# A change to a kernel

A Trainium2 kernel in raw Bass. Each change is traced through the code before it is run; then its result is given, and at the end why.

## The inputs

From the reference program:

~~~python
D_MODEL = 1024
BATCH = 1
SEQ = 256
DEPTH = 2
HEAD_DIM = 64
MOBA_HEADS = (D_MODEL // 2) // HEAD_DIM
MOBA_WIDTH = MOBA_HEADS * HEAD_DIM
DIFF_HEADS = (D_MODEL // 2) // (2 * HEAD_DIM)
DIFF_V_DIM = 2 * HEAD_DIM
DIFF_WIDTH = DIFF_HEADS * DIFF_V_DIM
MIX_WIDTH = MOBA_WIDTH + DIFF_WIDTH
IN_WIDTH = 3 * MOBA_WIDTH + 3 * DIFF_WIDTH
MOBA_BLOCK = 256
MOBA_TOPK = 3
MOBA_Q_CHUNK = 64
DENSE_Q_BLOCK = 128
ROPE_THETA = 500000.0
ROPE_DIM = HEAD_DIM // 4
D_FF = -(-(8 * D_MODEL) // (3 * 256)) * 256
N_MOD = 6
EPS = 1e-6
N_MEM = 256
D_MIX = D_MODEL
SB_HEADS = 8
SB_HEAD_DIM = (D_MIX // 2) // SB_HEADS
SB_WIDTH = SB_HEADS * SB_HEAD_DIM
SB_BLOCK = 128
RET_HEADS = 4
RET_HEAD_DIM = (D_MIX // 2) // RET_HEADS
RET_WIDTH = RET_HEADS * RET_HEAD_DIM
RET_CHUNK = 128
ROPE_BASE = 10000.0
IN_COLS = 3 * SB_WIDTH + 4 * RET_WIDTH
XA_HEADS = 4
XA_HEAD_DIM = D_MODEL // XA_HEADS
PEER_HEADS = 8
PEER_NKEYS = 128
PEER_N_EXPERTS = PEER_NKEYS * PEER_NKEYS
PEER_DQ = 256
def setup_inputs(seed=0):
    out = dict(first_inputs(seed))
    for name, value in second_inputs(seed + 1).items():
        if name != "x":
            out[name + "_2"] = value
    return out
def setup_inputs(seed=0):
    import zlib
    import numpy as np
    out = dict(_drawn_inputs(seed))
    spreads = {}
    factors = {'norm_mix': 3.203,
     'moba_q_norm': 5.181,
     'moba_k_norm': 5.237,
     'moba_out_norm': 3.075,
     'diff_q_norm': 4.977,
     'diff_k_norm': 4.772,
     'diff_subln': 3.96,
     'norm_ffn': 3.014,
     'mix_norm_2': 3.706,
     'sb_norm_2': 4.706,
     'ret_norm_2': 6.039,
     'xa_norm_2': 8.0,
     'mem_norm_2': 8.0,
     'peer_norm_2': 10.475,
     'final_norm_2': 31.993}
    for name, (base, spread) in spreads.items():
        noise = np.random.default_rng([zlib.crc32(name.encode()), seed]).standard_normal(out[name].shape)
        drawn = base * np.exp(spread * noise) if base else spread * noise
        out[name] = __import__('jax').numpy.asarray(drawn.astype(out[name].dtype))
    for name, factor in factors.items():
        out[name] = (out[name] * factor).astype(out[name].dtype)
    return out
~~~

## The kernel

This version passes the check below. Parts that the changes do not touch are left out, as marked.

~~~python
import math
from contextlib import ExitStack
import numpy as np
import concourse.bass as bass
from concourse import mybir
P = 128
F32 = mybir.dt.float32
F32R = mybir.dt.float32r
U32 = mybir.dt.uint32
I32 = mybir.dt.int32
ALU = mybir.AluOpType
ACT = mybir.ActivationFunctionType
X = mybir.AxisListType.X
S = 256
# ... lines 15 to 18 left out
UN = 2048
# ... lines 20 to 27 left out
class Queue:
    def __init__(self, sem):
        self.sem, self.items, self.n = sem, [], 0
    def add(self, fn, *after):
        self.n += 1
        self.items.append((flat(after), fn, self.sem, 1))
        return (self.sem, self.n)
    def dma(self, fn, done, count, *after):
        self.items.append((flat(after), fn, done, 16))
        return (done, count)
    def run(self, eng):
        seen = {}
        for waits, fn, sem, by in self.items:
            need = {}
            for s, v in waits:
                need[s] = max(v, need.get(s, 0))
            for s, v in need.items():
                if seen.get(s, 0) < v:
                    eng.wait_ge(s, v)
                    seen[s] = v
            if fn is not None:
                fn(eng).then_inc(sem, by)
def flat(x):
    if x is None:
        return []
    if isinstance(x, tuple) and len(x) == 2 and isinstance(x[1], int):
        return [x]
    return [t for y in x for t in flat(y)]
def program(nc, a, out):
    ctx = ExitStack()
    names = iter(range(10000))
    def sem():
        return ctx.enter_context(nc.semaphore(f"s{next(names)}"))
    base = 16512
    arena = ctx.enter_context(nc.sbuf_tensor("arena", [P, (229344 - base) // 4], F32))
    def at(name, off, n, dt):
        return nc.alloc_sbuf_tensor_at(name, [P, n], dt, offset=base + off)
    RAW = at("raw", 0, NRAW * UN, F32)
    HI = at("whi", 24576, NSP * UN, F32R)
# ... lines 67 to 73 stand in the diff
    MTH = at("mth", 73728 + 4 * 28672, 2048, F32R)
    MTL = at("mtl", 73728 + 4 * 30720, 2048, F32R)
    SM = at("small", 204800, 2000, F32)
    bank = [ctx.enter_context(nc.psum_tensor(f"bank{i}", [P, 512], F32)) for i in range(8)]
    bfree = [None] * 8
    PE, AC, VE, PO, SP = (Queue(sem()) for _ in range(5))
    rot_at = [0]
    def rot():
        rot_at[0] += 1
        return 4 + rot_at[0] % 4
    def ag(o, n):
        return AG[:, o:o + n]
    def loads(eng, dst, src, *after):
        return eng.dma(lambda e: e.dma_start(dst, src), sem(), 16, *after)
    IDN = SM[:, 0:128]
    IOTA = SM[:, 128:256]
    TI = SM[:, 256:512]
    TJ = SM[:, 512:768]
    TG = SM[:, 768:1024]
    COLS = SM[:, 1024:1152]
    CC = SM[:, 1152:1160]
    COND = SM[:, 1160:1168]
    MODC = SM[:, 1168:1232]
    NLAM = SM[:, 1232:1234]
    ONES = SM[:, 1240:1368]
    NHALF = SM[:, 1368:1400]
    ST = SM[:, 1400:1880]
    PID = SM[:, 1880:1882]
    t_const = loads(SP, SM[:, 0:256], a["const0"])
    t_cols = loads(SP, SM[:, 1024:1160], a["cols"])
    t_ones = [VE.add(lambda e: e.memset(ONES, 1.0)), VE.add(lambda e: e.memset(NHALF, -0.5))]
    def rstd(dst, ss, n, width, after):
        t = VE.add(lambda e: e.tensor_scalar(ss, ss, 1.0 / n, EPS, ALU.mult, ALU.add), after)
        return PO.add(lambda e: e.tensor_tensor(dst, ss, NHALF[:, 0:width], ALU.pow), t, t_ones)
# ... lines 108 to 138 left out
    rsem = [sem() for _ in range(NRAW)]
# ... lines 140 to 144 left out
    def raw(u):
        return RAW[:, (u % NRAW) * UN:(u % NRAW + 1) * UN]
    def fetch(u):
        if u < len(units):
            raw_tok[u] = SP.dma(lambda e: e.dma_start(raw(u), units[u][1]), rsem[u % NRAW], 16 * (u // NRAW + 1),
                                raw_free.get(u - NRAW))
# ... lines 151 to 153 left out
    BROW = AG[0:1, 26624:28672]
# ... lines 155 to 157 left out
    GR = [ag(2048 + 2048 * l, 2048) for l in range(DEPTH)]
    t_cond = AC.add(lambda e: e.activation(COND, CC, ACT.Silu), t_cols)
    def unit(u):
        kind = units[u]
        r = raw(u)
        if kind[0] == "w":
# ... lines 164 to 166 left out
            hi, lo = HI[:, s * UN:(s + 1) * UN], LO[:, s * UN:(s + 1) * UN]
            th = AC.add(lambda e: e.activation(hi, r, ACT.Copy), raw_tok[u], sp_done.get(k - NSP))
# ... lines 169 to 171 left out
        else:
            _, _, l, c, k = kind
# ... lines 174 to 189 left out
    def modfinish(l, c, t):
        cols = {0: [(0, 0), (1, 1)], 1: [(1, 2)], 2: [(0, 3)]}[c]
        reads = []
        for half, what in cols:
            b = rot()
            def f(e, half=half, b=b):
                for q in range(8):
                    m = e.matmul(bank[b][:, q:q + 1], MACC[:, half * 1024 + q * 128:half * 1024 + (q + 1) * 128],
                                 ONES[:, 0:1], start=True, stop=True)
                return m
            tp = PE.add(f, t, t_ones, bfree[b])
            reads.append(tp)
            dst = MODC[:, l * 32 + what * 8:l * 32 + what * 8 + 8]
            if what in (0, 2):
                te = VE.add(lambda e, dst=dst, b=b: e.tensor_copy(dst, bank[b][:, 0:8]), tp)
            else:
                g = COLS[:, l * 64 + (0 if what == 1 else 8):][:, 0:8]
                te = VE.add(lambda e, dst=dst, b=b, g=g: e.scalar_tensor_tensor(dst, bank[b][:, 0:8], 1.0, g, ALU.add,
# ... lines 208 to 210 left out
        if c:
            half = 0 if c == 1 else 1
            for q in range(2):
                b = rot()
                tp = PE.add(lambda e, q=q, b=b: e.matmul(bank[b][:, :], ONES,
                                                         MACC[:, half * 1024 + q * 512:half * 1024 + (q + 1) * 512],
                                                         start=True, stop=True), t, t_ones, bfree[b])
                reads.append(tp)
                dst = GR[l][:, (c - 1) * 1024 + q * 512:(c - 1) * 1024 + (q + 1) * 512]
                te = AC.add(lambda e, dst=dst, b=b: e.copy(dst, bank[b][:, :]), tp)
# ... lines 221 to 223 left out
    def run_jobs(force=False):
        while jobs and (force or jobs[0][0] <= n_used[0]):
            jobs.pop(0)[1]()
    def upto(k):
        while n_split[0] <= k and at_unit[0] < len(units):
            unit(at_unit[0])
            at_unit[0] += 1
    def take():
# ... lines 232 to 236 left out
        return k, HI[:, s * UN:(s + 1) * UN], LO[:, s * UN:(s + 1) * UN], sp_tok[k]
    def a_unit(b, H, L, after):
        k, hi, lo, t = take()
        hi, lo = (x.rearrange("p (k n) -> p k n", k=8) for x in (hi, lo))
        def f(e):
            for n in range(2):
                for q in range(8):
                    for i, (w, h) in enumerate(((hi, H), (lo, H), (hi, L))):
                        m = e.matmul(bank[b][:, n * 256:(n + 1) * 256], w[:, q, n * 128:(n + 1) * 128],
                                     h[:, q * 256:(q + 1) * 256], start=(q == 0 and i == 0), stop=(q == 7 and i == 2))
            return m
        sp_done[k] = PE.add(f, t, after, bfree[b])
        return sp_done[k]
    def b_unit(b2, H, L, half, after):
        k, hi, lo, t = take()
        hi, lo = (x.rearrange("p (k n) -> p k n", k=4) for x in (hi, lo))
        def f(e):
            for tt in range(2):
                for q in range(4):
                    o = (half * 4 + q) * 256 + tt * 128
                    for i, (w, h) in enumerate(((hi, H), (lo, H), (hi, L))):
                        m = e.matmul(bank[b2[tt]][:, :], h[:, o:o + 128], w[:, q, :],
                                     start=(half == 0 and q == 0 and i == 0), stop=(half == 1 and q == 3 and i == 2),
                                     skip_group_check=True)
            return m
        sp_done[k] = PE.add(f, t, after, [bfree[x] for x in b2] if half == 0 else None)
        return sp_done[k]
    def c_unit(H, L, o, first, last, after):
        k, hi, lo, t = take()
        hi, lo = (x.rearrange("p (k n) -> p k n", k=2) for x in (hi, lo))
        def f(e):
            for tt in range(2):
                for half in range(2):
                    for q in range(2):
                        p0 = o + q * 256 + tt * 128
                        for i, (w, h) in enumerate(((hi, H), (lo, H), (hi, L))):
                            m = e.matmul(bank[tt * 2 + half][:, :], h[:, p0:p0 + 128],
                                         w[:, q, half * 512:(half + 1) * 512], start=(first and q == 0 and i == 0),
                                         stop=(last and q == 1 and i == 2), skip_group_check=True)
            return m
        sp_done[k] = PE.add(f, t, after, bfree[0:4] if first else None)
        return sp_done[k]
    ht_free = [None]
    def split_ht(dh, dl, src, after):
        th = AC.add(lambda e: e.activation(dh, src, ACT.Copy), after)
        tl = VE.add(lambda e: e.tensor_tensor(dl, src, dh.bitcast(F32), ALU.subtract), th)
        return [th, tl]
    def turn_ht(src, scale, bias, H, L, tmp, after, free):
        toks = []
        for q in range(4):
            b = rot()
            def f(e, q=q, b=b):
                for k in range(2):
                    for tt in range(2):
                        m = e.transpose(bank[b][:, k * 256 + tt * 128:k * 256 + tt * 128 + 128],
                                        src[:, tt * 1024 + (2 * q + k) * 128:tt * 1024 + (2 * q + k + 1) * 128], IDN)
                return m
            tp = PE.add(f, after, t_const, bfree[b])
            te = []
            for k in range(2):
                c = 2 * q + k
                dst = tmp[:, c * 256:(c + 1) * 256]
# ... lines 299 to 303 left out
            sl = slice(q * 512, (q + 1) * 512)
# ... lines 305 to 315 left out
    def now():
        return [(q.sem, q.n) for q in (PE, AC, VE, PO) if q.n]
# ... lines 318 to 339 left out
    def softmax_rows(h, s_tok, b, spans, scale, pdst, st, free):
        toks, cols = [], [[ST[:, st + 3 * i + j:st + 3 * i + j + 1] for j in range(3)] for i in range(len(spans))]
        t = []
        for (c0, c1), (mx, nb, sm) in zip(spans, cols):
# ... lines 344 to 347 left out
        for (c0, c1), (mx, nb, sm) in zip(spans, cols):
            toks.append(AC.add(lambda e, c0=c0, c1=c1, nb=nb, sm=sm: e.activation(
                pdst[:, c0:c1], bank[b][:, c0:c1], ACT.Exp, bias=nb, scale=scale, accum_out=sm), t))
        bfree[b] = toks
        return toks
    XA = ag(0, 2048)
    ROWG = ag(8192, 512)
    CS = ag(8704, 64)
    MASK = ag(8768, 128)
    XN = ag(9216, 2048)
    TMP = ag(11264, 2048)
    PRQ = 13312
    PRV = 17408
    QKT = 19456
    PR = 23552
    PTR = 25088
    OO = 28672
# ... lines 365 to 377 left out
        tt_.append(VE.add(lambda e, t0=t0: e.tensor_scalar(W0[:, t0 * 16:t0 * 16 + 8], INV, POSF[:, t0:t0 + 1], None,
                                                           ALU.mult), t, t_mask))
        tt_.append(VE.add(lambda e, t0=t0: e.tensor_scalar(W0[:, t0 * 16 + 8:t0 * 16 + 16], INV, POSF[:, t0:t0 + 1],
                                                           None, ALU.mult), t, t_mask))
# ... lines 382 to 409 left out
        t_nlam.append(VE.add(lambda e, l=l, li=li: e.tensor_scalar(NLAM[:, l:l + 1], NLAM[:, l:l + 1], -li, None,
                                                                  ALU.add), tq))
        c0 = l * 64 + 16 + 4
        t_nlam.append(VE.add(lambda e, c0=c0, li=li: e.tensor_scalar(COLS[:, c0:c0 + 4], COLS[:, c0:c0 + 4], 1.0 - li,
                                                                    None, ALU.mult), t_cols))
    x_tok = [t_x]
    def mixer1(l):
        f0 = now()
        run_jobs_until((l, 1))
        toks = norm_ht(XA, XN, TMP, MODC[:, l * 32 + 8:l * 32 + 16], MODC[:, l * 32:l * 32 + 8], HTH, HTL, x_tok[0],
                       [ht_free[0], modtok[(l, 0)], modtok[(l, 1)]], f0)
        qk, vt = {}, {}
        for nb in range(6):
            bb = (rot(), rot())
            b_unit(bb, HTH, HTL, 0, toks)
            tg = b_unit(bb, HTH, HTL, 1, toks)
            for t in range(2):
                b = bb[t]
                if nb >= 4:
                    dst = ag(PRV + (nb - 4) * 1024 + t * 512, 512)
# ... lines 430 to 449 left out
                cs = CS[:, t * 32:(t + 1) * 32]
# ... lines 451 to 465 left out
    def turn_qk(nb, qk, f0):
        for t in range(2):
            b = (nb * 2 + t) % 4
            def f(e, b=b, t=t):
                for c in range(4):
                    m = e.transpose(bank[b][:, c * 128:(c + 1) * 128],
                                    ag(PRQ + nb * 1024 + t * 512 + c * 128, 128), IDN)
                return m
            tp = PE.add(f, qk[(nb, t)], bfree[b])
            dst = ag(QKT + nb * 1024, 1024).rearrange("p (c t n) -> p c t n", c=4, t=2)[:, :, t]
# ... lines 476 to 478 left out
    def attention1(l, qkt, vt, f0):
# ... lines 480 to 488 left out
            def f(e):
                e.matmul(bank[b][:, 0:128], qT(0), kT[:, 0:128], start=True, stop=False)
                e.matmul(bank[b][:, 0:128], IDN, MASK, start=False, stop=True)
                e.matmul(bank[b][:, 128:256], qT(1), kT[:, 0:128], start=True, stop=True)
                e.matmul(bank[b][:, 256:384], qT(1), kT[:, 128:256], start=True, stop=False)
                return e.matmul(bank[b][:, 256:384], IDN, MASK, start=False, stop=True)
# ... lines 495 to 498 left out
            def f(e):
                for i in range(3):
                    m = e.transpose(bank[b][:, i * 128:(i + 1) * 128], p[:, i * 128:(i + 1) * 128], IDN)
                return m
# ... lines 503 to 510 left out
            def f(e):
                e.matmul(bank[ob][:, c0:c0 + d], pt[:, 0:128], v(0), start=True, stop=True)
                e.matmul(bank[ob + 1][:, c0:c0 + d], pt[:, 128:256], v(0), start=True, stop=False)
                return e.matmul(bank[ob + 1][:, c0:c0 + d], pt[:, 256:384], v(1), start=False, stop=True)
# ... lines 515 to 522 left out
        for h in range(8):
            b, ts = scores(0, h)
# ... lines 525 to 533 left out
        for h in range(4):
            toks = []
            ps = []
            for m in range(2):
                b, ts = scores(2, 2 * h + m)
                p = ag(PR + ((2 * h + m) % 4) * 384, 384)
                ps.append(p)
                st = 88 + 6 * (2 * h + m)
                toks.append(softmax_rows(h, ts, b, spans, 0.125, p, st, [ring, f0]))
            st = 88 + 12 * h
# ... lines 544 to 580 left out
        toks = turn_ht(ag(OO, 2048), COLS[:, l * 64 + 16:l * 64 + 24], None, HTH, HTL, TMP, [res, t_nlam],
                       ht_free[0])
        for i in range(4):
            tg = c_unit(HTH, HTL, i * 512, i == 0, i == 3, toks)
        ht_free[0] = tg
        return tg
    def PE_last():
        return (PE.sem, PE.n)
    def run_jobs_until(key):
        while key not in modtok:
# ... lines 591 to 597 left out
    def ffn1(l, x_t):
        f0 = now()
        run_jobs_until((l, 3))
        toks = norm_ht(XA, XN, TMP, MODC[:, l * 32 + 24:l * 32 + 32], MODC[:, l * 32 + 16:l * 32 + 24], HTH, HTL, x_t,
# ... lines 602 to 606 left out
        for i in range(11):
            bg, bu = rot(), rot()
            tg = a_unit(bg, HTH, HTL, toks)
# ... lines 610 to 617 left out
            sl = slice((i % 2) * 512, (i % 2 + 1) * 512)
# ... lines 619 to 624 left out
    for l in range(DEPTH):
        tg = mixer1(l)
        run_jobs_until((l, "g", 0, 1))
        xt = add_y(GR[l][:, 0:1024], TMP, tg, [modtok[(l, "g", 0, q)] for q in range(2)])
        tg = ffn1(l, xt)
# ... lines 630 to 635 left out
    SBQ, SBK = 8960, 9984
    RQ, RK = 11008, 12032
# ... lines 638 to 641 left out
    KT, VM = 23296, 25344
    def gcols(l, i):
        return COLS[:, l * 64 + 24 + i * 8:l * 64 + 32 + i * 8]
    def mixer2(l):
        f0 = now()
        t_k2 = loads(SP, ag(CST, 2816), a["const2"], f0)
        toks = norm_ht(XA, XN2, TMP2, gcols(l, 0), None, HTH, HTL, x_tok[0], ht_free[0], f0)
        got = {}
        for i in range(4):
            b = rot()
            tg = a_unit(b, HTH, HTL, toks)
            dst = ag((SBQ, SBK)[i // 2] + (i % 2) * 512, 512)
# ... lines 654 to 657 left out
        def rows(base, name, func):
            bb = (rot(), rot())
            b_unit(bb, HTH, HTL, 0, toks)
            tg = b_unit(bb, HTH, HTL, 1, toks)
            for t in range(2):
                dst = ag(base + t * 512, 512)
# ... lines 664 to 671 left out
        for i in range(4):
            b = rot()
            tg = a_unit(b, HTH, HTL, toks)
            x1 = ag(RT + (i % 2) * 1024, 512)
            m2 = ag(RT + (i % 2) * 1024 + 512, 512)
            dst = ag((RQ, RK)[i // 2] + (i % 2) * 512, 512)
# ... lines 678 to 699 left out
        for h in range(8):
# ... lines 701 to 707 left out
            t4 = VE.add(lambda e, b=b, w=w, sp_=sp_: e.scalar_tensor_tensor(sp_, bank[b][:, 0:384], 0.0, w, ALU.max,
                                                                           ALU.add), t3, ring.get(h - 3), f0)
            bfree[b] = t4
            dv = sp_.rearrange("p (a n) -> p a n", a=3)[:, 0:3:2]
            t5 = PO.add(lambda e, dv=dv: e.affine_select(out=dv, in_=dv, compare_op=ALU.is_gt, fill=0.0, base=0,
                                                         pattern=[[0, 2], [1, 128]], channel_multiplier=-1), t4)
            def later(h=h, w=w, sp_=sp_, t5=t5):
                b = rot()
                def f(e):
                    for i in range(3):
                        o = slice(i * 128, (i + 1) * 128)
                        zs(e, b, h, i, False)
                        m = e.matmul(bank[b][:, o], TNEG, sp_[:, o], start=False, stop=i != 1)
                        if i == 1:
                            e.matmul(bank[b][:, o], ONEG, sp_[:, 256:384], start=False, stop=True)
                    return m
                ti = PE.add(f, t5, t_k2, bfree[b])
                ta = AC.add(lambda e: e.activation(w, bank[b][:, 0:384], ACT.Exp), ti)
                bfree[b] = ta
                av = w.rearrange("p (a n) -> p a n", a=3)[:, 0:3:2]
                tm = PO.add(lambda e: e.affine_select(out=av, in_=av, compare_op=ALU.is_gt, fill=0.0, base=0,
                                                      pattern=[[0, 2], [1, 128]], channel_multiplier=-1), ta)
                v = lambda t: ag(SBV + t * 512 + h * 64, 64)
                def last(tm=tm):
                    def f(e):
                        o = slice(h * 64, h * 64 + 64)
                        e.matmul(bank[0][:, o], w[:, 0:128], v(0), start=True, stop=True)
                        e.matmul(bank[1][:, o], w[:, 128:256], v(0), start=True, stop=False)
                        return e.matmul(bank[1][:, o], w[:, 256:384], v(1), start=False, stop=True)
                    ring[h] = PE.add(f, tm, got[("sv", 0)], got[("sv", 1)], bfree[0], bfree[1])
# ... lines 738 to 744 left out
        while pend:
            x = pend.pop(0)
            x = x()
            if x is None:
# ... lines 749 to 751 left out
        rk = [got[("r", i)] for i in range(4)]
        rtok = []
        for h in range(4):
            b = rot()
            p0, c = 64 * (h % 2), h // 2
            def f(e, b=b, p0=p0, c=c):
                for i in range(2):
                    q = AG[p0:p0 + 64, RQ + c * 512 + i * 256:][:, 0:256]
                    k = AG[p0:p0 + 64, RK + c * 512 + i * 256:][:, 0:256]
                    e.matmul(bank[b][:, 0:256], k[:, 0:128], q, start=i == 0, stop=i == 1, skip_group_check=True)
                for i in range(2):
                    q = AG[p0:p0 + 64, RQ + c * 512 + i * 256:][:, 0:256]
                    k = AG[p0:p0 + 64, RK + c * 512 + i * 256:][:, 0:256]
                    m = e.matmul(bank[b][:, 256:384], k[:, 128:256], q[:, 128:256], start=i == 0, stop=i == 1,
                                 skip_group_check=True)
                return m
            tz = PE.add(f, rk, bfree[b])
# ... lines 769 to 773 left out
            def f(e, h=h, w=w, v=v):
                o = slice(h * 128, h * 128 + 128)
                e.matmul(bank[2][:, o], w[:, 0:128], v(0), start=True, stop=True)
                e.matmul(bank[3][:, o], w[:, 128:256], v(0), start=True, stop=False)
                return e.matmul(bank[3][:, o], w[:, 256:384], v(1), start=False, stop=True)
            rtok = [PE.add(f, td, got[("rv", 0)], got[("rv", 1)], bfree[2], bfree[3])]
        res = []
        for t in range(2):
            o = ag(OO2 + t * 1024, 1024)
            ta = AC.add(lambda e, t=t, o=o: e.copy(o[:, 0:512], bank[t][:, :]), otok, f0)
            tb = AC.add(lambda e, t=t, o=o: e.copy(o[:, 512:1024], bank[2 + t][:, :]), rtok, f0)
            bfree[t], bfree[2 + t] = ta, tb
            s0 = 168 + 32 * t
            sq = XN2[:, t * 1024:(t + 1) * 1024]
            res.append(head_scale(o[:, 0:512], 8, 64, ST[:, s0:s0 + 8], ST[:, s0 + 8:s0 + 16], sq[:, 0:512], ta))
            ov = o[:, 512:1024].rearrange("p (n d) -> p n d", n=4)
            mu = ST[:, s0 + 24:s0 + 28]
            t1 = VE.add(lambda e, mu=mu, ov=ov: e.tensor_reduce(mu, ov, X, ALU.add), tb)
            t1 = VE.add(lambda e, mu=mu: e.tensor_scalar(mu, mu, 1.0 / 128, None, ALU.mult), t1)
            t1 = VE.add(lambda e, mu=mu, ov=ov: e.tensor_tensor(ov, ov, mu.unsqueeze(2).broadcast_to([P, 4, 128]),
# ... lines 794 to 796 left out
            res.append(VE.add(lambda e, t=t, o=o: e.tensor_tensor(o[:, 512:1024], o[:, 512:1024],
                                                                 ag(SRG + t * 512, 512), ALU.mult), t1,
                              got[("rg", t)]))
        toks = turn_ht(ag(OO2, 2048), gcols(l, 1), None, HTH, HTL, TMP2, res, ht_free[0])
        for i in range(4):
            tg = c_unit(HTH, HTL, i * 512, i == 0, i == 3, toks)
        ht_free[0] = tg
        x_tok[0] = add_y(None, None, tg, None)
    def memory(l):
        f0 = now()
        MEM = ag(KT, 2048)
        tm = [loads(SP, ag(KT + t * 1024, 1024), a["mem"][t * 128:(t + 1) * 128, :], f0) for t in range(2)]
        toks = norm_ht(MEM, XN2, TMP2, gcols(l, 3), None, MTH, MTL, tm, f0, f0)
        got = []
        for i in range(4):
            b = rot()
            tg = a_unit(b, MTH, MTL, toks)
            dst = ag(KT + i * 512, 512)
            te = AC.add(lambda e, b=b, dst=dst: e.copy(dst, bank[b][:, :]), tg, toks)
            bfree[b] = te
            got.append(te)
        for i in range(2):
            bb = (rot(), rot())
            b_unit(bb, MTH, MTL, 0, toks)
            tg = b_unit(bb, MTH, MTL, 1, toks)
            for t in range(2):
                dst = ag(VM + t * 1024 + i * 512, 512)
                te = AC.add(lambda e, t=t, bb=bb, dst=dst: e.copy(dst, bank[bb[t]][:, :]), tg, f0)
                bfree[bb[t]] = te
                got.append(te)
        return got
    def cross(l, mt):
        f0 = now()
        toks = norm_ht(XA, XN2, TMP2, gcols(l, 2), None, HTH, HTL, x_tok[0], ht_free[0], f0)
        QT = 8960
        got = []
        for i in range(4):
            b = rot()
            tg = a_unit(b, HTH, HTL, toks)
            dst = ag(QT + i * 512, 512)
            te = AC.add(lambda e, b=b, dst=dst: e.copy(dst, bank[b][:, :]), tg, f0)
            bfree[b] = te
            got.append(te)
        ht_free[0] = tg
# ... lines 841 to 843 left out
        for h in range(4):
            b = rot()
            def f(e, b=b, h=h):
                for t in range(2):
                    for i in range(2):
                        o = (2 * h + i) * 256
                        m = e.matmul(bank[b][:, t * 256:(t + 1) * 256], ag(QT + o + t * 128, 128), ag(KT + o, 256),
                                     start=i == 0, stop=i == 1, skip_group_check=True)
                return m
            ts = PE.add(f, got, mt, bfree[b])
            p = ag(13056 + (h % 2) * 512, 512)
            pt = ag(14080 + (h % 2) * 512, 512)
            st = 40 + 6 * h
            tk = softmax_rows(h, ts, b, ((0, 256), (256, 512)), 0.0625, p, st, [pr.get(h - 2), f0])
            sums = ST[:, st:st + 6].rearrange("p (t j) -> p t j", t=2)[:, :, 2]
# ... lines 859 to 864 left out
            def later(h=h, p=p, pt=pt, tn=tn):
                b = rot()
                def f(e):
                    for m_ in range(2):
                        for t in range(2):
                            m = e.transpose(bank[b][:, m_ * 256 + t * 128:m_ * 256 + t * 128 + 128],
                                            p[:, t * 256 + m_ * 128:t * 256 + m_ * 128 + 128], IDN)
                    return m
                tp = PE.add(f, tn, bfree[b])
                te = AC.add(lambda e: e.copy(pt, bank[b][:, :]), tp, f0, pr.get(("o", h - 2)))
                bfree[b] = te
                pr[h] = tp
                b2 = rot()
# ... lines 878 to 882 left out
                                         pt[:, m_ * 256:(m_ + 1) * 256], start=m_ == 0, stop=m_ == 1,
                                         skip_group_check=True)
                    return m
                to = PE.add(g, te, mt, bfree[b2])
                pr[("o", h)] = to
                sl = slice(h * 512, (h + 1) * 512)
                r = split_ht(HTH[:, sl], HTL[:, sl], bank[b2][:, :], [to, ht_free[0]])
                bfree[b2] = r
                hts.extend(r)
            if pend:
                pend.pop(0)()
            pend.append(later)
        pend.pop(0)()
        for i in range(4):
            tg = c_unit(HTH, HTL, i * 512, i == 0, i == 3, hts)
        ht_free[0] = tg
        x_tok[0] = add_y(None, None, tg, None)
    scratch = nc.dram_tensor("xs", [2 * P, D], F32, kind="Internal").ap()
    def peer(l):
        f0 = now()
        toks = norm_ht(XA, XN2, TMP2, gcols(l, 4), None, HTH, HTL, x_tok[0], ht_free[0], f0)
        spill = [SP.dma(lambda e, t=t: e.dma_start(scratch[t * P:(t + 1) * P, :], ag(t * 1024, 1024)), sem(), 16,
                        x_tok[0]) for t in range(2)]
        QT, KY, SC = 13312, 17408, 19456
        t_keys = loads(SP, ag(KY, 2048), a["keys"][l], f0)
        TV, TIU, TIF, BV, BP, AF, BF = (23552 + 512 * i for i in range(7))
        E1, E2 = 27136, 29184
# ... lines 910 to 941 stand in the diff
            def s2():
                top[key, 1] = VE.add(lambda e: e.max_index(idx[:, 0:8].bitcast(U32), val[:, 0:8], src), top[key, 0])
                top[key, 2] = VE.add(lambda e: e.match_replace(rep, val[:, 0:8], src, LOW), top[key, 0], wfree)
            def s3():
                top[key, 3] = VE.add(lambda e: e.max(val[:, 8:16], rep), top[key, 2])
            def s4():
                top[key, 4] = VE.add(lambda e: e.max_index(idx[:, 8:16].bitcast(U32), val[:, 8:16], rep), top[key, 3])
            return [(0.25, s1), (0.5, s2), (0.25, s3), (0.25, s4)]
# ... lines 950 to 977 stand in the diff
                x1 = VE.add(lambda e: e.tensor_scalar(u1, bp, 4, None, ALU.logical_shift_right), VE_last())
                x2 = VE.add(lambda e: e.tensor_scalar(u2, bp, 15, None, ALU.bitwise_and), VE_last())
# ... lines 980 to 988 stand in the diff
                        VE_last())
                    top["p", t, w] = x
# ... lines 991 to 1005 stand in the diff
                gv = g.rearrange("p (h k) -> p h k", h=8)
                ss, ri = ag(SS + t * 16, 8), ag(SS + t * 16 + 8, 8)
                x = VE.add(lambda e: e.tensor_tensor(gv, bv, bv[:, :, 0:1].broadcast_to([P, 8, 16]), ALU.subtract),
                           VE_last())
                top["s", t] = AC.add(lambda e: e.activation(g, g, ACT.Exp), x)
                def rest():
                    x = VE.add(lambda e: e.tensor_reduce(ss, gv, X, ALU.add), top["s", t])
                    x = VE.add(lambda e: e.reciprocal(ri, ss), x)
                    top["g", t] = VE.add(lambda e: e.tensor_tensor(gv, gv, ri.unsqueeze(2).broadcast_to([P, 8, 16]),
# ... lines 1015 to 1026 stand in the diff
                b = rot()
                def f(e, b=b, t=t):
                    for i in range(3):
                        m = e.transpose(bank[b][:, i * 128:(i + 1) * 128], ag(II + (t * 3 + i) * 128, 128), IDN)
                    return m
                tp = PE.add(f, top["r", t, 0], top["r", t, 1], top["g", t], bfree[b])
                dst = SM[:, 256:1024].rearrange("p (i t n) -> p i t n", i=3, t=2)[:, :, t]
                te = VE.add(lambda e, b=b, dst=dst: e.tensor_copy(dst, bank[b][:, 0:384].rearrange(
                    "p (i n) -> p i n", i=3)), tp, f0)
# ... lines 1036 to 1105 stand in the diff
    def VE_last():
        return (VE.sem, VE.n)
    for l in range(DEPTH):
        mixer2(l)
        mt = memory(l)
        cross(l, mt)
        peer(l)
    f0 = now()
    GF = ag(6144, 1024)
    tgf = loads(SP, GF, a["gfin"].partition_broadcast(P), f0)
    ss, rs = ST[:, 0:2], ST[:, 2:4]
    tq = [AC.add(lambda e, t=t: e.activation(XN2[:, t * 1024:(t + 1) * 1024], ag(t * 1024, 1024), ACT.Square,
                                             accum_out=ss[:, t:t + 1]), x_tok[0], f0) for t in range(2)]
    tr = rstd(rs, ss, D, 2, tq)
    for t in range(2):
        o = XN2[:, t * 1024:(t + 1) * 1024]
        tx = VE.add(lambda e, t=t, o=o: e.scalar_tensor_tensor(o, ag(t * 1024, 1024), rs[:, t:t + 1], GF, ALU.mult,
                                                               ALU.mult), tr, tgf)
        td = SP.dma(lambda e, t=t, o=o: e.dma_start(out[t * P:(t + 1) * P, :], o), sem(), 16, tx)
        SP.items.append(([td], None, None, 0))
    block = ctx.enter_context(nc.Block())
    block.sync(lambda e: SP.run(e))
    block.scalar(lambda e: AC.run(e))
    block.vector(lambda e: VE.run(e))
    block.gpsimd(lambda e: PO.run(e))
    block.tensor(lambda e: PE.run(e))
    ctx.close()
def tables():
    p = np.arange(P)
    c0 = np.concatenate([np.eye(P), np.tile(np.arange(P), (P, 1))], 1)
    mask = np.where(p[None, :] <= p[:, None], 0.0, NEG)
    inv = np.float32(500000.0) ** (-np.arange(0, 16, 2, dtype=np.float32) / np.float32(16))
    c1 = np.concatenate([mask, np.tile(inv, (P, 1))], 1)
# ... lines 1139 to 1148 left out
    c2 = np.concatenate([cos, cos, -sin, sin, *dec, tneg, -np.ones((P, P))], 1)
    return c0.astype(np.float32), c1.astype(np.float32), c2.astype(np.float32)
def lay_out(v):
    v = {k: np.asarray(x) for k, x in v.items()}
    L = DEPTH
    asc = np.ascontiguousarray
    def a_form(w):
        n = w.shape[2] // 256
        return asc(w.reshape(L, 8, P, n, 256).transpose(0, 3, 2, 1, 4)).reshape(L, n, P, UN)
    def b_form(w):
        n = w.shape[2] // 512
        return asc(w.reshape(L, 2, 4, P, n, 512).transpose(0, 4, 1, 3, 2, 5)).reshape(L, 2 * n, P, UN)
    def c_form(w):
        n = w.shape[1] // 256
        return asc(w.reshape(L, n, 2, P, 1024).transpose(0, 1, 3, 2, 4)).reshape(L, n, P, UN)
# ... lines 1164 to 1172 left out
    def col(x):
        return x.reshape(-1, P).T
    cols = []
    for l in range(L):
        cols += [col(v["norm_mix"][l]), col(v["norm_ffn"][l]),
# ... lines 1178 to 1180 left out
    cols.append(col(v["c"].reshape(-1)))
    rowg = np.concatenate([v[n][l] for l in range(L) for n in ("moba_q_norm", "moba_k_norm", "diff_q_norm",
                                                               "diff_k_norm")])
    return {
        "const0": c0, "const1": c1, "const2": c2,
        "cols": asc(np.concatenate(cols, 1)), "rowg": rowg,
        "lam": asc(v["diff_lambda"].reshape(-1)),
        "x": asc(v["x"][0]), "mem": asc(v["mem_2"][0]), "pos": asc(v["positions"][0].reshape(2, P).T),
        "bmod": asc(v["b_mod"].reshape(L, 3, 1, 2048)),
        "wmod": asc(v["w_mod"].reshape(L, 8, P, 3, UN).transpose(0, 3, 1, 2, 4)),
# ... lines 1191 to 1193 left out
        "keys": asc(v["peer_keys_2"].reshape(L, 16, P, P).transpose(0, 3, 1, 2)).reshape(L, P, UN),
        "pu": asc(v["peer_u_2"].reshape(L, P, 64, 2, 8, P).transpose(0, 2, 5, 4, 3, 1)).reshape(L, 64, P, UN),
# ... lines 1196 to 1208 left out
~~~

## The check

Each version is built for the chip and then run in the instruction-level simulator with its race detector on. The run must end, and the outputs must be finite and agree with the reference within bounds. A version can fail by a data race, a semaphore race, a deadlock, NaN or inf, wrong values, a read of memory that it has not written, or a refusal by the build. The simulator fills memory that was never written with NaN and refuses most reads of bytes that still belong to an earlier tile.

## Change 1, to the kernel above

~~~diff
--- before.py
+++ after.py
@@ -67,7 +67,8 @@
     LO = at("wlo", 40960, NSP * UN, F32R)
     HTH = at("hth", 57344, UN, F32R)
     HTL = at("htl", 65536, UN, F32R)
-    OH = at("onehot", 57344, 2 * UN, F32)
+    OHA = at("onehota", 57344 + 4096, 1024, F32)
+    OHB = at("onehotb", 65536 + 4096, 1024, F32)
     AG = at("big", 73728, 32768, F32)
     HIDH = at("hidh", 73728 + 4 * 30720, 1024, F32R)
     HIDL = at("hidl", 73728 + 4 * 31744, 1024, F32R)
@@ -910,32 +911,9 @@
         RP = 31232
         II = 31744
         SS = 32512
-        got = []
-        for i in range(8):
-            b = rot()
-            tg = a_unit(b, HTH, HTL, toks)
-            dst = ag(QT + i * 512, 512)
-            te = AC.add(lambda e, b=b, dst=dst: e.copy(dst, bank[b][:, :]), tg, f0)
-            bfree[b] = te
-            got.append(te)
-        sct = {}
-        for q in range(4):
-            for t in range(2):
-                b = (q * 2 + t) % 4
-                def f(e, b=b, q=q, t=t):
-                    for i in range(4):
-                        hp = 4 * q + i
-                        m = e.matmul(bank[b][:, i * 128:(i + 1) * 128], ag(QT + hp * 256 + t * 128, 128),
-                                     ag(KY + hp * 128, 128), start=True, stop=True)
-                    return m
-                ts = PE.add(f, got, t_keys, bfree[b])
-                dst = ag(SC + t * 2048 + q * 512, 512)
-                te = AC.add(lambda e, b=b, dst=dst: e.copy(dst, bank[b][:, :]), ts, f0)
-                bfree[b] = te
-                sct[(t, q)] = te
-        score_done = PE_last()
         work = []
         top = {}
+        sct = {}
         def top16(src, val, idx, rep, w, after, key, wfree=None):
             def s1():
                 top[key, 0] = VE.add(lambda e: e.max(val[:, 0:8], src), after() if callable(after) else after)
@@ -950,28 +928,30 @@
         def zipped(xs):
             for step in zip(*xs):
                 work.extend(step)
-        for t in range(2):
-            for g in range(4):
-                zipped([top16(ag(SC + t * 2048 + hp * 128, 128), ag(TV + t * 256 + hp * 16, 16),
-                              ag(TIU + t * 256 + hp * 16, 16), ag(RP + (hp % 4) * 128, 128), 128, sct[(t, hp // 4)],
-                              ("a", t, hp)) for hp in range(4 * g, 4 * g + 4)])
+        def head_work(h):
+            for t in range(2):
+                zipped([top16(ag(SC + (h * 4 + t * 2 + p) * 128, 128), ag(TV + t * 256 + (2 * h + p) * 16, 16),
+                              ag(TIU + t * 256 + (2 * h + p) * 16, 16), ag(RP + (2 * t + p) * 128, 128), 128,
+                              sct[h], ("a", t, 2 * h + p)) for p in range(2)])
+            cs = []
+            for t in range(2):
+                cand = ag(E1 + t * 256, 256)
+                rep = ag(E1 + 512 + t * 256, 256)
+                def mk(t=t, cand=cand):
+                    v0 = ag(TV + t * 256 + 2 * h * 16, 16).unsqueeze(2).broadcast_to([P, 16, 16])
+                    v1 = ag(TV + t * 256 + (2 * h + 1) * 16, 16).unsqueeze(1).broadcast_to([P, 16, 16])
+                    top["m", t, h] = VE.add(lambda e: e.tensor_tensor(
+                        cand.rearrange("p (a b) -> p a b", a=16), v0, v1, ALU.add),
+                        top[("a", t, 2 * h), 3], top[("a", t, 2 * h + 1), 3])
+                cs.append([(0.35, mk)] + top16(cand, ag(BV + t * 128 + h * 16, 16), ag(BP + t * 128 + h * 16, 16),
+                                               rep, 256, lambda t=t: top["m", t, h], ("b", t, h)))
+            zipped(cs)
+        def tail_work():
+          for t in range(2):
             def conv(t=t):
                 top["c", t] = VE.add(lambda e: e.tensor_copy(ag(TIF + t * 256, 256),
                                                              ag(TIU + t * 256, 256).bitcast(U32)), VE_last())
             work.append((0.4, conv))
-            for hg in range(4):
-                cs = []
-                for h in (2 * hg, 2 * hg + 1):
-                    cand = ag(E1 + (h % 2) * 256, 256)
-                    rep = ag(E1 + 512 + (h % 2) * 256, 256)
-                    def mk(t=t, h=h, cand=cand):
-                        v0 = ag(TV + t * 256 + 2 * h * 16, 16).unsqueeze(2).broadcast_to([P, 16, 16])
-                        v1 = ag(TV + t * 256 + (2 * h + 1) * 16, 16).unsqueeze(1).broadcast_to([P, 16, 16])
-                        top["m", t, h] = VE.add(lambda e: e.tensor_tensor(
-                            cand.rearrange("p (a b) -> p a b", a=16), v0, v1, ALU.add), VE_last())
-                    cs.append([(0.35, mk)] + top16(cand, ag(BV + t * 128 + h * 16, 16), ag(BP + t * 128 + h * 16, 16),
-                                                   rep, 256, lambda t=t, h=h: top["m", t, h], ("b", t, h)))
-                zipped(cs)
             def nums(t=t):
                 bp = ag(BP + t * 128, 128).bitcast(U32)
                 u1, u2 = ag(AF + 256 + t * 128, 128).bitcast(U32), ag(BF + 256 + t * 128, 128).bitcast(U32)
@@ -980,9 +960,10 @@
                 top["n", t] = [VE.add(lambda e: e.tensor_copy(ag(AF + t * 128, 128), u1), x1),
                                VE.add(lambda e: e.tensor_copy(ag(BF + t * 128, 128), u2), x2)]
             work.append((1.0, nums))
+            reds = []
             for w, srcn, which in ((0, AF, 0), (1, BF, 1)):
                 def pick(t=t, w=w, srcn=srcn):
-                    ev = ag(E1, 2048).rearrange("p (s a) -> p s a", s=128)
+                    ev = ag((E1, E2)[w], 2048).rearrange("p (s a) -> p s a", s=128)
                     x = VE.add(lambda e: e.tensor_tensor(
                         ev, ag(srcn + t * 128, 128).unsqueeze(2).broadcast_to([P, 128, 16]),
                         IOTA[:, 0:16].unsqueeze(1).broadcast_to([P, 128, 16]), ALU.is_equal), top["n", t],
@@ -991,15 +972,16 @@
                 def mul(t=t, w=w):
                     x = top["p", t, w]
                     for h in range(8):
-                        eh = ag(E1 + h * 256, 256).rearrange("p (k a) -> p k a", k=16)
+                        eh = ag((E1, E2)[w] + h * 256, 256).rearrange("p (k a) -> p k a", k=16)
                         tf = ag(TIF + t * 256 + (2 * h + w) * 16, 16).unsqueeze(1).broadcast_to([P, 16, 16])
-                        y = VE.add(lambda e, eh=eh, tf=tf: e.tensor_tensor(eh, eh, tf, ALU.mult), x, top["c", t])
+                        y = PO.add(lambda e, eh=eh, tf=tf: e.tensor_tensor(eh, eh, tf, ALU.mult), x, top["c", t])
                     top["q", t, w] = y
                 def red(t=t, w=w):
                     top["r", t, w] = VE.add(lambda e: e.tensor_reduce(
-                        ag(II + (t * 3 + w) * 128, 128), ag(E1, 2048).rearrange("p (s a) -> p s a", s=128), X,
+                        ag(II + (t * 3 + w) * 128, 128), ag((E1, E2)[w], 2048).rearrange("p (s a) -> p s a", s=128), X,
                         ALU.add), top["q", t, w])
-                work.extend([(2.2, pick), (2.7, mul), (2.2, red)])
+                work.extend([(2.2, pick), (0.0, mul)])
+                reds.append((2.2, red))
             def soft(t=t):
                 bv = ag(BV + t * 128, 128).rearrange("p (h k) -> p h k", h=8)
                 g = ag(II + (t * 3 + 2) * 128, 128)
@@ -1015,12 +997,16 @@
                                                                    ALU.mult), x)
                 top["rest", t] = rest
             work.append((0.3, soft))
+            work.append((2.2, reds[0][1]))
             work.append((0.6, lambda t=t: top["rest", t]()))
-        n_work = sum(w for w, _ in work)
+            work.append((2.2, reds[1][1]))
+        spent = [0.0]
         def some(us):
+            us += spent[0]
             while work and us > 0:
                 us -= work[0][0]
                 work.pop(0)[1]()
+            spent[0] = min(us, 0.0)
         def finish_top():
             some(1e9)
             for t in range(2):
@@ -1036,70 +1022,120 @@
                 bfree[b] = te
                 top["T", t] = te
             return [top["T", 0], top["T", 1]]
+        got = []
+        for i in range(9):
+            if i < 8:
+                b = rot()
+                tg = a_unit(b, HTH, HTL, toks)
+                dst = ag(QT + i * 512, 512)
+                te = AC.add(lambda e, b=b, dst=dst: e.copy(dst, bank[b][:, :]), tg, f0)
+                bfree[b] = te
+                got.append(te)
+            if i:
+                h = i - 1
+                b = h % 4
+                def f(e, b=b, h=h):
+                    for t in range(2):
+                        for p in range(2):
+                            m = e.matmul(bank[b][:, (t * 2 + p) * 128:(t * 2 + p + 1) * 128],
+                                         ag(QT + (2 * h + p) * 256 + t * 128, 128), ag(KY + (2 * h + p) * 128, 128),
+                                         start=True, stop=True)
+                    return m
+                ts = PE.add(f, got[h], t_keys, bfree[b])
+                dst = ag(SC + h * 512, 512)
+                sct[h] = AC.add(lambda e, b=b, dst=dst: e.copy(dst, bank[b][:, :]), ts, f0)
+                bfree[b] = sct[h]
+                head_work(h)
+                some(2.2)
+        score_done = PE_last()
+        tail_work()
+        agv = AG[:, :].rearrange("p (j t) -> p t j", t=256)
+        gt, ev = {}, {}
+        ohfree = [None, None]
+        OHS = [[ag(30720, 1024), ag(31744, 1024)],
+               [OHA[:, :], OHB[:, :]]]
+        def hot(half, g, after, pool_g):
+            w = OHS[half][g % 2]
+            A = w[:, 0:512].rearrange("p (t i) -> p t i", t=4)
+            B = w[:, 512:768].rearrange("p (t j) -> p t j", t=4)
+            four = lambda x, n: x[:, 4 * g:4 * g + 4].unsqueeze(2).broadcast_to([P, 4, n])
+            ta = VE.add(lambda e: e.tensor_tensor(A, IOTA.unsqueeze(1).broadcast_to([P, 4, 128]), four(TI, 128),
+                                                  ALU.is_equal), after, gt.get((half, g - 2)))
+            cols = IOTA[:, half * 64:half * 64 + 64].unsqueeze(1).broadcast_to([P, 4, 64])
+            tb = VE.add(lambda e: e.tensor_tensor(B, cols, four(TJ, 64), ALU.is_equal), after,
+                        gt.get((half, g - 2)))
+            eng = PO if pool_g else VE
+            tb = eng.add(lambda e: e.tensor_tensor(B, B, four(TG, 64), ALU.mult), tb, after)
+            b = rot()
+            def f(e):
+                for i in range(4):
+                    m = e.matmul(bank[b][:, i * 64:(i + 1) * 64], A[:, i], B[:, i], start=True, stop=True)
+                return m
+            def mm():
+                gt[half, g] = PE.add(f, ta, tb, bfree[b])
+            def weigh():
+                st = w[:, 768:1024]
+                v = agv[:, 4 * g:4 * g + 4, half * 64:half * 64 + 64]
+                te = AC.add(lambda e: e.copy(st, bank[b][:, 0:256]), gt[half, g], ev.get((half, g - 2)), after)
+                bfree[b] = te
+                ev[half, g] = PO.add(lambda e: e.tensor_tensor(v, st.rearrange("p (t j) -> p t j", t=4), v,
+                                                               ALU.mult), te, gl)
+            return mm, weigh
+        stage = {"n": 0, "mm": [], "w": []}
+        def groups(half, n, after, pool_g):
+            for w in stage["w"]:
+                w()
+            stage["w"] = []
+            for mm, w in stage["mm"]:
+                mm()
+                stage["w"].append(w)
+            stage["mm"] = []
+            while n > 0 and stage["n"] < 64:
+                stage["mm"].append(hot(half, stage["n"], after, pool_g))
+                stage["n"] += 1
+                n -= 1
         gl = []
         t_top = None
         for u in range(64):
+            if u == 32:
+                t_top = finish_top()
+            if 33 <= u < 60:
+                groups(0, 2 if u < 50 else 3, t_top, False)
+            if u == 60:
+                while stage["n"] < 64 or stage["mm"] or stage["w"]:
+                    groups(0, 2, t_top, False)
             b = rot()
             tg = a_unit(b, HTH, HTL, toks)
-            if t_top is None:
-                some(2.6)
-                if not work or u == 40:
-                    t_top = finish_top()
+            if u < 32:
+                some(2.7)
             lim = [spill, toks] if u * 512 < 6144 else []
             if (u + 1) * 512 > QT:
                 lim = [score_done]
             if (u + 1) * 512 > SC:
                 lim = [score_done, t_top]
+            if (u + 1) * 512 > 30720:
+                lim = [ev[0, 62], ev[0, 63], gt[0, 63], t_top]
             te = AC.add(lambda e, b=b, u=u: e.activation(ag(u * 512, 512), bank[b][:, :], ACT.Gelu), tg, lim)
             bfree[b] = te
             gl.append(te)
         mm1 = tg
-        ohf = {}
-        agv = AG[:, :].rearrange("p (j t) -> p t j", t=256)
-        gt = {}
-        ev = {}
-        def hot(g):
-            r = []
-            for i in range(4):
-                tok = 4 * g + i
-                o = (tok % 16) * 256
-                r.append(VE.add(lambda e, o=o, tok=tok: e.tensor_scalar(OH[:, o:o + 128], IOTA, TI[:, tok:tok + 1],
-                                                                       None, ALU.is_equal), t_top, mm1,
-                                gt.get(g - 4)))
-                r.append(VE.add(lambda e, o=o, tok=tok: e.tensor_scalar(OH[:, o + 128:o + 256], IOTA,
-                                                                       TJ[:, tok:tok + 1], TG[:, tok:tok + 1],
-                                                                       ALU.is_equal, ALU.mult)))
-            b = rot()
-            def f(e, g=g, b=b):
-                for i in range(4):
-                    o = ((4 * g + i) % 16) * 256
-                    m = e.matmul(bank[b][:, i * 128:(i + 1) * 128], OH[:, o:o + 128], OH[:, o + 128:o + 256],
-                                 start=True, stop=True)
-                return m
-            gt[g] = PE.add(f, r, bfree[b])
-            return b
-        def weigh(g, b):
-            v = agv[:, 4 * g:4 * g + 4, :]
-            ev[g] = VE.add(lambda e: e.tensor_tensor(v, bank[b][:, :].rearrange("p (t j) -> p t j", t=4), v,
-                                                     ALU.mult), gt[g], gl)
-            bfree[b] = ev[g]
-        pb = hot(0)
-        for g in range(1, 64):
-            nb = hot(g)
-            weigh(g - 1, pb)
-            pb = nb
-        weigh(63, pb)
+        stage["n"] = 0
         wt, wd = {}, {}
         def wsplit(v):
             if v >= 64:
                 return
-            sl = slice((v % 4) * 512, (v % 4 + 1) * 512)
-            wt[v] = split_ht(HTH[:, sl], HTL[:, sl], ag(v * 512, 512), [ev[63], gt[63], wd.get(v - 4)])
+            sl = slice((v % 2) * 512, (v % 2 + 1) * 512)
+            src = [ev[0, 62], ev[0, 63]] if v < 32 else [ev[1, 62], ev[1, 63]]
+            wt[v] = split_ht(HTH[:, sl], HTL[:, sl], ag(v * 512, 512), [src, mm1, wd.get(v - 2)])
         wsplit(0)
-        wsplit(1)
         for v in range(64):
-            wd[v] = c_unit(HTH, HTL, (v % 4) * 512, v == 0, v == 63, wt[v])
-            wsplit(v + 2)
+            if v < 31:
+                groups(1, 2 if v < 20 else 3, [t_top, mm1], True)
+            if v == 31:
+                while stage["n"] < 64 or stage["mm"] or stage["w"]:
+                    groups(1, 2, [t_top, mm1], True)
+            wsplit(v + 1)
+            wd[v] = c_unit(HTH, HTL, (v % 2) * 512, v == 0, v == 63, wt[v])
         ht_free[0] = wd[63]
         back = [loads(SP, ag(t * 1024, 1024), scratch[t * P:(t + 1) * P, :], wd[3], wt[3], spill) for t in range(2)]
         x_tok[0] = add_y(None, None, [wd[63], back], None)
~~~

### Trace

1. Diff by hunk.
- `OH` (4096 words over HTH/HTL) becomes `OHA` = HTH words 1024..2047 and `OHB` = HTL words 1024..2047.
- The QT/score block moves down. Top-k work is built per head (`head_work`), with RP slots `2t+p` and candidates at `E1 + t*256`.
- `tail_work`: pick/mul/red use E1 for w=0 and E2 for w=1; `mul` moves to PO.
- `some` carries overspent time in `spent`.
- A new loop of 9 trips interleaves `a_unit` on banks 4..7 with scores on banks `h % 4`.
- New `hot`, `weigh`, `groups`, `stage`: one-hot groups of 4 tokens, two slots per half, banks from `rot()`.
- In the `u` loop, `groups(0, ...)` runs for u=33..59 and drains at 60. In the `v` loop, `groups(1, ...)` runs for v=0..30 and drains at 31. `wsplit` uses two slots.

2. Space and aliases. HTH starts at 57344 and HTL at 65536, both 8192 bytes. OHA is 61440..65535 and OHB 69632..73727. `wsplit` uses `(v % 2) * 512` with 512 words, so words 0..1023: disjoint. Half 1 one-hots wait `mm1`, the last `a_unit` reader of HTH/HTL. No overlap there.

3. Scores. Trip i=1: h=0, bank 0, PE waits `got[0]`, which wrote QT words 0..511, chunks 0 and 1. Trip 8: h=7 reads chunks 14 and 15, written by `got[7]`. Results go to `SC + h*512`, read back at `SC + (h*4+t*2+p)*128`: layouts match, and 8*512 ends at 23552 = TV.

4. Is an RP slot rewritten while it is read? `s2` of head h+1 waits `top[key, 0]`, a VE count later than head h's `s4`, so the earlier reads have finished. `mk` waits both `top[("a", ...), 3]`, later than the previous head's candidate reads. Ordered.

5. E1/E2 between VE and PO. t=0: pick0 (VE), mul0 (PO, waits `top["p"]`), pick1, mul1, then red0 and red1 wait `top["q"]`. For t=1 pick0 waits `VE_last()`, after red1 of t=0. E2 ends at 31232 = RP. PO operands are all SBUF, so that engine may use them. Waits name only instructions added earlier, so these queues form no cycle.

6. Half 0 slots lie at 30720 and 31744, over E2, RP and II. `hot` waits `t_top`, which follows the transposes of II and both reds. Gelu units 60..63 write 30720..32767 after `ev[0, 62], ev[0, 63], gt[0, 63]`. The `u == 60` drain creates those keys first. `weigh` on half 0 covers words 0..16383, units 0..31, all in `gl` by u=34. Closed.

7. One-hot slot reuse, n=2. `groups` first runs pending `w()`, then pending `mm()`, then calls `hot`. At u=34, mm(0) and mm(1) set `gt[0,0]` and `gt[0,1]`; then hot(2) and hot(3) wait on them. Slot reuse is covered.

8. Slot reuse, n=3. Trips u=33..49 are 17 calls, groups 0..33. At u=50 the call makes hot(34), hot(35), hot(36) before any of their `mm()` runs. For hot(36), `gt.get((half, g - 2))` asks for `gt[0,34]`, which does not exist; it returns None and `flat` drops it. Slot `36 % 2` = 0 is the slot of hot(34). VE therefore writes A and B of group 36 over group 34's with only `t_top` as a wait.

9. Does another line order PE's read for group 34 against that write? mm(34) is added at u=51 and waits `ta`, `tb` of group 34 and `bfree[b]`, an ACT token. None of these follows hot(36) on VE. An indirect order could come only from `a_unit` at u=50 waiting on a weight split queued on VE after hot(36). The body of `take` and the lo split are left out. With NSP buffers and `sp_done.get(k - NSP)`, a lookahead is plausible, and then the split of unit 50 precedes hot(36). The shown lines supply no wait. If order did arise, it would be the wrong one: mm(34) would read group 36's one-hots.

10. The same in half 1: v=0..19 gives groups 0..39, and v=20 builds 40, 41, 42. hot(42) lacks `gt[1,40]`. `c_unit(20)` waits `wt[20]`, split before these hots. Again no printed order.

11. PSUM banks in half 0, n=2. Let `rot` stand at k before u=33. hot(0) gets k+1, hot(1) k+2, `a_unit` k+3. At u=34 mm(0) and mm(1) are queued on banks k+1 and k+2; hot(2) takes k+4, hot(3) k+5, and `a_unit` takes k+6, the same bank as k+2. `bfree` of that bank is still old, since `weigh` for group 1 runs at u=35. Unit 34's matmuls, in order on PE, overwrite group 1's product.

12. Is that a race too? At u=35 the ACT copy of `bank[b][:, 0:256]` is queued behind unit 34's Gelu, which waited `tg`. The copy is ordered but reads the projection instead of the gates. These are wrong finite values for odd groups up to about 33. With three groups plus one unit, four `rot()` calls are made and a bank is not retaken.

13. Remaining places: `wsplit(v+1)` before `c_unit(v)` waits `wd[v-1]`, set in the previous trip, and v=32 comes after the half 1 drain. `back` overwrites words 0..2047 after `wd[3]` and `wt[3]`. No fault.

14. Ranking. The bank overwrite makes values wrong on every schedule but shows only at the final comparison. The missing slot wait at u=50 leaves VE's write and PE's read of 30720.. unordered on the printed lines, and a race detector would report that during the run. The forecast is a data race, with wrong values behind it should the left-out split happen to order the pair.

Verdict before the run: it fails with a data race (chance of passing: 3 in 100).

### Result

The version failed with a data race.

~~~text
RaceCondition: Single-core race (core 0)
READ(big_56) without proper synchronization with prior op WRITE(big_56) which is DVE instruction #1211, but this READ is only synchronized with DVE instructions through #1205.
Prior Instruction I-7024 : DVE TensorTensor wait:S[s2]>=1210 out=[dt.float32@big_56_set+31232:[[32768, 128], [1, 256]]] in=[dt.float32@big_56_set+31232:[[32768, 128], [1, 256]], dt.float32@small_61_set+912:[[2000, 128], [1, 4], [0, 64]]] op=AluOpType.mult  update:S[s2]++1
Current Instruction I-19704 :  PE Matmult wait:S[s2]>=1205 out=[dt.float32@bank5_set:[[512, 128], [1, 64]]] in=[dt.float32@big_56_set+31232:[[32768, 128], [1, 64]], dt.float32@big_56_set+30720:[[32768, 128], [1, 128]]] start_tensor_calc=True stop_tensor_calc=True tile_size=(128, 128) tile_position=(0, 0) 
~~~

## Trying a fix

Steps 8 and 9: offset 912 is TG plus 4*36, so #1211 is `hot(36)`; the PE read, waiting 1205, is group 34. Its product must be queued before the third `hot`. Step 11's bank overwrite is mended too: `rot()` moves into `mm`.

~~~diff
--- before.py
+++ after.py
@@ -1067,12 +1067,14 @@
             eng = PO if pool_g else VE
             tb = eng.add(lambda e: e.tensor_tensor(B, B, four(TG, 64), ALU.mult), tb, after)
-            b = rot()
+            bk = []
             def f(e):
                 for i in range(4):
-                    m = e.matmul(bank[b][:, i * 64:(i + 1) * 64], A[:, i], B[:, i], start=True, stop=True)
+                    m = e.matmul(bank[bk[0]][:, i * 64:(i + 1) * 64], A[:, i], B[:, i], start=True, stop=True)
                 return m
             def mm():
-                gt[half, g] = PE.add(f, ta, tb, bfree[b])
+                bk.append(rot())
+                gt[half, g] = PE.add(f, ta, tb, bfree[bk[0]])
             def weigh():
+                b = bk[0]
                 st = w[:, 768:1024]
                 v = agv[:, 4 * g:4 * g + 4, half * 64:half * 64 + 64]
@@ -1092,4 +1094,8 @@
             stage["mm"] = []
             while n > 0 and stage["n"] < 64:
+                if len(stage["mm"]) == 2:
+                    mm, w = stage["mm"].pop(0)
+                    mm()
+                    stage["w"].append(w)
                 stage["mm"].append(hot(half, stage["n"], after, pool_g))
                 stage["n"] += 1
~~~

At most two products stay pending, so every `hot(g)` finds the token of group g - 2, in both halves. Between two rounds of `weigh` at most three products and one `a_unit` take banks, four distinct ones, each with its current `bfree`. Every wait still names an instruction added earlier, so no cycle arises. What remains is a fault in left-out lines or in the later schedule, which the early stop hid; that risk looks modest. Chance of passing: 85 in 100.

The patched version passed the check.

The pass confirms that the reported race is gone and that nothing else in the check fails; the patched version was not run on a chip. The patch cures the fault in both halves, since both use `groups`. It keeps the batches of three, and gives up the one-trip lag for the first group of each. The move of `rot()` into `mm` was not tested alone.

## Why change 1 failed

The deciding rule comes from the code: a reuse wait exists only if its token exists when the writer is built. A missing key gives None, and `flat` drops it. Before the change, `hot(g)` itself added the matmul that sets `gt[g]`, so `gt.get(g - 4)` always found its reader.

The bank overwrite follows a like rule, read from the code and shown by no run: `bfree` guards a bank only once its evacuation is queued. The old loop called `weigh` for one group right after the next group's `hot`, with no `a_unit` between. The change let a unit take the bank of a product not yet copied.

A chip would be harmed too (not run): the Trainium skill's architecture overview calls unsynchronised access by independent engines a real hazard.

The trace in hindsight. The forecast of the trace was right. Step 8 decided it, with the exact group and slot. Step 10 names the same gap in half 1, which no run shows; the patched version closes it in the same lines.

Steps 11 and 12 name a real second fault in the failing version, likely wrong values, not run. The patched version lacks it, because a bank is taken only when its product is queued, and its copy is queued before `rot()` returns to that bank. One number in step 12 is loose: "odd groups up to about 33". The last group hit is 31. Group 33's matmuls come at u = 50, where four `rot()` calls give the unit another bank.

Step 9 leaned on the left-out `take` and lo split. The result settles that doubt: nothing ordered the pair.

To carry over. When a software pipeline's batch grows past its slot count, check that each reuse wait taken with `.get` names a reader already issued when the writer is built, since a missing key silently drops the wait.
